# A change to a kernel

A Trainium2 kernel in raw Bass. Each change is traced through the code before it is run; then its result is given, and at the end why.

## The inputs

From the reference program:

~~~python
D_MODEL = 1024
BATCH = 1
SEQ = 256
DEPTH = 2
CTX_LEN = 256
GRID_W = 64
Q_BLOCK = 128
ROPE_THETA = 10000.0
EPS = 1e-6
MLA_HEADS = 6
MLA_Q_RANK = 256
MLA_KV_RANK = 128
MLA_NOPE = 64
MLA_ROPE = 32
MLA_V = 64
MLA_WIDTH = MLA_HEADS * MLA_V
GQA_HEADS = 6
GQA_KV_HEADS = 2
GQA_HEAD_DIM = 64
GQA_WIDTH = GQA_HEADS * GQA_HEAD_DIM
CONV_CH = 256
CONV_K = 31
MIX_WIDTH = MLA_WIDTH + GQA_WIDTH + CONV_CH
L_MLA_KV = 0
L_MLA_KR = L_MLA_KV + MLA_KV_RANK
L_GQA_K = L_MLA_KR + MLA_ROPE
L_GQA_V = L_GQA_K + GQA_KV_HEADS * GQA_HEAD_DIM
KV_COLS = L_GQA_V + GQA_KV_HEADS * GQA_HEAD_DIM
OFF_MLA_Q = 0
OFF_KV = OFF_MLA_Q + MLA_Q_RANK
OFF_GQA_Q = OFF_KV + KV_COLS
OFF_CONV = OFF_GQA_Q + GQA_WIDTH
OFF_GATE = OFF_CONV + 2 * CONV_CH
IN_COLS = OFF_GATE + MIX_WIDTH
N_MIXERS = 3
DA_HEADS = 8
DA_HEAD_DIM = 64
DA_V_DIM = 2 * DA_HEAD_DIM
ROPE_F = DA_HEAD_DIM // 4
FN_GROUPS = 8
FN_GROUP_DIM = D_MODEL // FN_GROUPS
HY_ORDER = 2
HY_EMB = 33
HY_BANDS = (HY_EMB - 1) // 2
def setup_inputs(seed=0):
    out = dict(first_inputs(seed))
    for name, value in second_inputs(seed + 1).items():
        if name != "x":
            out[name + "_2"] = value
    return out
def setup_inputs(seed=0):
    import zlib
    import numpy as np
    out = dict(_drawn_inputs(seed))
    spreads = {}
    factors = {'ctx': 3.001,
     'norm_w': 5.288,
     'b_mod': 4.539,
     'mla_q_norm': 7.526,
     'mla_kv_norm': 8.0,
     'gqa_q_norm': 8.0,
     'gqa_k_norm': 8.0,
     'conv_dw_b': 8.0,
     'conv_ln_w': 8.0,
     'conv_ln_b': 8.0,
     'conv_pw_b': 8.0,
     'norm1_g_2': 8.0,
     'norm2_g_2': 3.69,
     'attn_lq1_2': 5.543,
     'attn_lk1_2': 8.0,
     'attn_subln_g_2': 8.0,
     'fnet_b_o_2': 7.095,
     'final_g_2': 2.839}
    for name, (base, spread) in spreads.items():
        noise = np.random.default_rng([zlib.crc32(name.encode()), seed]).standard_normal(out[name].shape)
        drawn = base * np.exp(spread * noise) if base else spread * noise
        out[name] = __import__('jax').numpy.asarray(drawn.astype(out[name].dtype))
    for name, factor in factors.items():
        out[name] = (out[name] * factor).astype(out[name].dtype)
    return out
~~~

## The kernel

This version passes the check below. Parts that the changes do not touch are left out, as marked.

~~~python
from contextlib import ExitStack
import math
import numpy as np
import concourse.bass as bass
from concourse import mybir
F32 = mybir.dt.float32
F32R = mybir.dt.float32r
I32 = mybir.dt.int32
U32 = mybir.dt.uint32
ALU = mybir.AluOpType
ACT = mybir.ActivationFunctionType
AX_X = mybir.AxisListType.X
P = 128
D = 1024
KT = D // P
LAT = 256
TOK = 512
EPS = 1e-6
GRID_W = 64
THETA = 10000.0
MLA_HEADS, NOPE, ROPE, MLA_V, Q_RANK = 6, 64, 32, 64, 256
QK = NOPE + ROPE
GQA_D = 64
CONV_CH, CONV_K = 256, 31
PAD = CONV_K // 2
ROW = LAT + 2 * PAD
C_Q, C_KV, C_KR, C_GK, C_GV, C_GQ, C_CONV, C_GATE, C_END = 0, 256, 384, 416, 544, 672, 1056, 1568, 2592
UQ_COLS, UKV_COLS = MLA_HEADS * QK, MLA_HEADS * (NOPE + MLA_V)
DA_HEADS = 8
D_FF = 3584
FF_TILES = D_FF // P
EXPERTS = 8
SLOTS = 128
OVER = 3
FAR = 4096.0
LAM_INIT = 0.8 - 0.6 * math.exp(0.0)
SLOT = 4096
RING = 4
FRONT_RING = 3
MOE_RING = 7
HALF = SLOT // 2
HI_RING = 3
FF_CHUNKS = D_FF // 512
R_NORM, R_N1, R_N2, R_FB, R_FINAL, R_FINAL2, R_C, R_BMOD, R_ADA, R_ALL = 0, 2, 4, 6, 7, 8, 9, 13, 19, 31
S_MQ, S_MKV, S_GQ, S_GK, S_DWB, S_LNW, S_LNB, S_PWB, S_SUB, S_ALL = 0, 4, 6, 8, 10, 14, 18, 22, 26, 27
T_ID, T_SEL, T_PART, T_RED, T_EPS, T_FRONT = 0, 128, 136, 137, 142, 160
T_ONES, T_ROT, T_ROT32 = 160, 288, 416
T_COS, T_SIN, T_COS32, T_SIN32 = 448, 704, 960, 1216
T_DFT, T_DFTC, T_DFTS, T_IOTA, T_UPPER, T_ALL = 1472, 1728, 2240, 2752, 3008, 3136
FIRST = [(0, 0), (0, 1)]
FILL = [[(0, 2), (1, 0), (1, 1)], [(1, 2), (2, 0), (2, 1)], [(2, 4), (2, 5), (3, 0), (3, 1), (3, 2)]]
NORM_FILL = {2: [(2, 2)], 3: [(2, 3)], 4: [(3, 3)], 5: [(3, 4)], 6: [(3, 5)]}
# ... lines 53 to 57 left out
    def rotation(n, half):
        r = np.zeros((n, n), np.float32)
        for m in range(n):
            if m % (2 * half) < half:
                r[m + half, m] = -1.0
            else:
                r[m - half, m] = 1.0
        return r
    def angles(n, half):
        tok = np.arange(LAT)
        freqs = (np.float32(THETA) ** (-np.arange(half, dtype=np.float32) / np.float32(half))).astype(np.float32)
        m = np.arange(n)
        pos = np.where((m // (2 * half) % 2 == 0)[:, None], (tok // GRID_W)[None, :], (tok % GRID_W)[None, :])
        ang = pos.astype(np.float32) * freqs[m % half][:, None]
        return np.cos(ang.astype(np.float64)), np.sin(ang.astype(np.float64))
# ... lines 73 to 96 left out
    def __init__(self):
        self.g = 0
    def next(self):
        b, n = self.g % 8, self.g // 8
        self.g += 1
        return b, n
    def skip(self, n):
        self.g += n
def weight_chunks(a):
    def cols(w, c0, c1):
        return [(w[:, c0:c1].rearrange("(k p) n -> p k n", p=P), c1 - c0, 0)]
    def mods(parts):
        out = []
        for m, part in parts:
            w = (a["w_mod"][0], a["w_mod"][1], a["ada_w_2"][0], a["ada_w_2"][1])[m]
            out += [(f"mod{m}.{c}", cols(w, 512 * c, 512 * c + 512)) for c in (2 * part, 2 * part + 1)]
        return out
    def layer(l):
        w = a["w_in"][l]
        small = [(a["mla_w_uq"][l].rearrange("(k p) n -> p k n", p=P), UQ_COLS, 0),
                 (a["mla_w_ukv"][l].rearrange("(k p) n -> p k n", p=P), UKV_COLS, 2 * UQ_COLS)]
        inner = [("in.conv", cols(w, C_CONV, C_GATE)), ("in.q", cols(w, C_Q, C_GK)), ("in.kv", cols(w, C_GK, C_GQ)),
                 ("in.gq", cols(w, C_GQ, C_CONV)), ("in.g0", cols(w, C_GATE, C_GATE + 512)),
                 ("in.g1", cols(w, C_GATE + 512, C_END)), ("pw", cols(a["conv_pw_w"][l], 0, CONV_CH)), ("small", small)]
        return inner, [(f"out{c}", cols(a["w_out"][l], 512 * c, 512 * c + 512)) for c in range(2)]
# ... lines 122 to 134 left out
def build(nc, a, table, out, dumps=None):
# ... lines 136 to 149 left out
    moe_slots = list(range(RING, MOE_RING)) + [slots[i] for i in range(len(chunks) - RING, len(chunks))]
    with ExitStack() as ctx:
        def sb(name, shape, dt=F32):
            return ctx.enter_context(nc.sbuf_tensor(name, shape, dt))
        def sem(name):
            return ctx.enter_context(nc.semaphore(name))
        S_SCRATCH = 21400
        with ExitStack() as under:
            ring, H, modrow, scratch = [under.enter_context(nc.sbuf_tensor(name, shape, F32)) for name, shape in (
                ("ring", [P, RING * SLOT]), ("H", [P, KT, TOK]), ("modrow", [P, 2, 512]), ("scratch", [P, S_SCRATCH]))]
            X = under.enter_context(nc.sbuf_tensor("X", [P, KT, TOK], F32))
# ... lines 161 to 181 left out
        def view(off, *shape, memory=scratch):
            n = int(np.prod(shape))
            assert off + n <= S_SCRATCH, (off, shape)
            v = memory[:, off:off + n]
            if len(shape) == 2:
                return v.rearrange("p (a b) -> p a b", a=shape[0])
            if len(shape) == 3:
                return v.rearrange("p (a b c) -> p a b c", a=shape[0], b=shape[1])
            return v
# ... lines 191 to 194 left out
        QM = view(0, MLA_HEADS, TOK)
        KM = view(3072, MLA_HEADS, TOK)
        QG = view(6144, 3, TOK)
        KG = view(7680, 2, TOK)
        VM = view(8704, 4, MLA_HEADS * MLA_V)
        VG = view(10240, 4, P)
        GATE = view(10752, KT, TOK)
        SQ = [view(4096 + TOK * i, TOK) for i in range(4)] + [view(8704 + TOK * i, TOK) for i in range(3)]
        HHI = view(0, KT, TOK, memory=scratch_r)
        GATE_LO = view(10752, KT, TOK, memory=scratch_r)
        H_HI = H_r[:, :].rearrange("p (k t) -> p k t", k=KT)
        UP = view(14848, 2, 2, ROW)
        UP_FLAT = view(14848, 4 * ROW)
        CONV = view(15992, 2, TOK)
        PR = view(17016, 2, 2, TOK)
        PT = view(19064, 2, 8, P)
        CONV_SQ = view(20088, 2, TOK)
        CQ = view(17016, 2, TOK)
        CKV = view(18040, TOK)
        KR = view(18552, TOK)
        SIG = [view(19064, TOK), view(20088, TOK)]
        ROTS = view(19576, TOK)
        VT = view(19576, TOK)
# ... lines 218 to 226 left out
        HID = view(0, FF_TILES, LAT)
        SI2 = view(FF_TILES * LAT, 2, LAT)
        HID_HI = view(FF_TILES * LAT + 2 * LAT, FF_TILES, LAT, memory=scratch_r)
        HID_LO = view(0, FF_TILES, LAT, memory=scratch_r)
        FF_PARTS = (2 * FF_TILES + 2) * LAT
        HN_LO = H_r[:, :].rearrange("p (k t) -> p k t", k=KT)[:, :, 0:LAT]
        HN_HI = H_r[:, :].rearrange("p (k t) -> p k t", k=KT)[:, :, LAT:TOK]
        FG = view(12288, KT, 2, LAT)
        M0 = (MOE_RING - RING) * SLOT
        H2T = view(M0, 2, D)
        HE = view(M0 + 2048, KT, SLOTS, memory=scratch_r)
        HE_LO = modrow_r[:, :, :]
        PICK = view(M0 + 3072, 2, 2, P)
        PLACE = view(M0 + 3584, LAT, memory=scratch_r)
        slot_gate = sb("slot_gate", [P, 1])
        SIL = cond[:, :, :, :].rearrange("p a b c -> p (a b c)")[:, 0:512]
        HIDDEN = view(M0 + 3840, 512)
        HT = view(M0 + 4352, 2, 4, SLOTS, memory=scratch_r)
        HT_LO = view(M0 + 5376, 2, 4, SLOTS, memory=scratch_r)
        Y_HI, Y_LO = X_r[:, 0:4, LAT:TOK], X_r[:, 4:8, LAT:TOK]
        HI_PARTS = [H_r[:, 0:HALF], H_r[:, HALF:2 * HALF], view(M0 + 6400, HALF, memory=scratch_r)]
        R0 = M0 + 6400 + HALF
        LG = view(R0, 2, 8)
        MX = view(R0 + 16, 2, 8)
        IXF = view(R0 + 48, 2, 8)
        OH1 = view(R0 + 64, 2, 8)
        OH2 = view(R0 + 80, 2, 8)
        MASK = view(R0 + 96, 2, 8)
        GW = view(R0 + 112, 2, 8)
        DIF = view(R0 + 128, 2)
        EXD = view(R0 + 130, 2)
        G1 = view(R0 + 132, 2)
        G2 = view(R0 + 134, 2)
        POSM = view(R0 + 136, 2, 8)
        NMSK = view(R0 + 152, 2, 8)
        OVR = view(R0 + 168, 1)
        RNK = view(R0 + 169, 1)
        SELR = view(R0 + 170, 3)
        LISTF = view(R0 + 173, 32)
        IXU = sb("IXU", [P, 2, 8], U32)
        LIST = sb("LIST", [1, 32], I32)
        bank = [ctx.enter_context(nc.psum_tensor(f"bank{b}", [P, 512], F32)) for b in range(8)]
# ... lines 269 to 278 left out
        weights_landed = [sem(f"weights_landed{s}") for s in range(MOE_RING)]
        weights_used = [sem(f"weights_used{s}") for s in range(MOE_RING)]
# ... lines 281 to 318 left out
        hi_ready = sem("hi_ready")
        lo_ready = sem("lo_ready")
        hi_used = sem("hi_used")
# ... lines 322 to 328 left out
        def queries(l):
            return TOK if l == 0 else LAT
        def streams(n):
            return [(s, s * LAT, (s + 1) * LAT) for s in range(n // LAT)]
# ... lines 333 to 355 left out
        def unit1(l, u):
            per = 4 if l == 0 else 2
            stream = u % per // 2
            return (3, 4, 5, 0, 1, 2)[u // per], stream, u % 2, (TOK, LAT)[stream]
        def norm_params(i):
            return [(TOK, 0, 1, 0, R_NORM), (TOK, 1, 1, 0, R_NORM + 1), (LAT, None, None, None, R_FINAL),
                    (TOK, 2, 1, 0, R_N1), (LAT, 2, 4, 3, R_N2), (LAT, 3, 1, 0, R_N1 + 1),
                    (LAT, 3, 4, 3, R_N2 + 1), (LAT, None, None, None, R_FINAL2)][i]
        def squares(i):
            if i == 5:
                return H[:, :, LAT:TOK]
            return view(6144 if i in (1, 2) else 10752 if i < 5 else 12288, KT, TOK)
        def layer_specs(l):
            nq = queries(l)
            return [([SQ[0][:, 0:nq], SQ[1][:, 0:nq]], 1, 1, nq), ([SQ[2]], 2, 1, TOK),
                    ([SQ[3]], 3, 2, TOK)] + [([SQ[4 + j][:, 0:nq]], 3, 2, nq) for j in range(3)]
        def conv_specs(l):
            nq = queries(l)
            return [([CONV_SQ[:, c, 0:nq] for c in range(2)], 1, 1, nq)]
        TAPS = [(10, 10, 10, 10, 5, 10, 7), (3, 14, 16, 6, 4, 8, 11)]
        def spec_columns(specs):
            at, c = [], 0
            for _, _, nb, n in specs:
                at.append(c)
                c += nb * (n // P)
            return at, c
        def moe_order():
            order = []
            for i in range(FF_CHUNKS):
                order.append(("w1", i))
                order.append(("w3", i))
                if i:
                    order.append(("w2", i - 1))
            return order + [("w2", FF_CHUNKS - 1)]
        def moe_source(kind, e, i):
            w = a[f"moe_{kind}_2"][0]
            if kind == "w2":
                return w[bass.ds(e, 1), 512 * i:512 * i + 512, :].rearrange("e (k p) n -> p (e k) n", p=P)
            return w[bass.ds(e, 1), :, 512 * i:512 * i + 512].rearrange("e (k p) n -> p (e k) n", p=P)
        def moe_slot(s, kind):
            v = ring[:, s * SLOT:(s + 1) * SLOT] if s < RING else scratch[:, (s - RING) * SLOT:(s - RING + 1) * SLOT]
            return v.rearrange("p (k n) -> p k n", k=4 if kind == "w2" else KT)
        def half_chunks():
            return [(2 * c + half, c, kind, i, half) for c, (kind, i) in enumerate(moe_order()) for half in range(2)]
        FF_HALVES = [(f"{w}.{c}", half) for c in range(FF_CHUNKS) for half in range(2) for w in ("w1", "w3")]
        FF_HALVES += [(f"w2.{m}", half) for m in range(KT) for half in range(2)]
        def ff_half(n, memory):
            name, half = FF_HALVES[n]
            s0 = slots[index[name][0]] * SLOT
            if name.startswith("w2"):
                rows = FF_TILES // 2
                return memory[:, s0 + rows * P * half:s0 + rows * P * (half + 1)].rearrange("p (k n) -> p k n", k=rows)
            return memory[:, s0:s0 + SLOT].rearrange("p (k n) -> p k n", k=KT)[:, :, 2 * P * half:2 * P * half + 2 * P]
        def ff_high(n):
            rows, width = (FF_TILES // 2, P) if FF_HALVES[n][0].startswith("w2") else (KT, 2 * P)
            return view(FF_PARTS + n % HI_RING * HALF, rows, width, memory=scratch_r)
        HALVES1 = []
        for l in range(2):
# ... lines 414 to 422 left out
        def raw1(n, memory):
            name, l, c0, c1 = HALVES1[n]
            s0, width = slots[index[name][l]] * SLOT, WIDTH1.get(name, 512)
            w = memory[:, s0:s0 + KT * width].rearrange("p (k n) -> p k n", k=KT)
            return w[:, 4 * c1:4 * c1 + 4, :] if c0 is None else w[:, :, c0:c1]
        def high1(n):
            name, l, c0, c1 = HALVES1[n]
            rows, width = (4, 512) if c0 is None else (KT, c1 - c0)
            o = FRONT_RING * SLOT + n % 2 * HALF
            return ring_r[:, o:o + rows * width].rearrange("p (k n) -> p k n", k=rows)
        SPLIT_BEFORE = SPLIT1 + len(FF_HALVES)
        COMBINED = ((2, 8, 8), (1, 8, 8), (3, 2, 2), (4, 2, 2))
        HALVES = 2 * len(moe_order())
        assert HALVES % HI_RING == 0 and len(moe_order()) % MOE_RING == 0
        def half_slot(h, in_ring, in_scratch):
            s, off = moe_slots[h // 2 % MOE_RING], h % 2 * HALF
            memory, s = (in_ring, s) if s < RING else (in_scratch, s - RING)
            return memory[:, s * SLOT + off:s * SLOT + off + HALF]
        def raw_half(h):
            return half_slot(h, ring, scratch)
        def low_half(h):
            return half_slot(h, ring_r, scratch_r)
        def moe_events():
            events, split = [], 0
            for c, (kind, i) in enumerate(moe_order()):
                while split < min(2 * c + HI_RING + 1, HALVES):
                    events.append(("split", split))
                    split += 1
                    if split == HI_RING:
                        events.append(("gates", 0))
                if kind == "w1":
                    events.append(("silu", i))
                    if i:
                        events.append(("hidden", i - 1))
                if kind == "w3":
                    events.append(("multiply", i))
                if (kind, i) == ("w2", FF_CHUNKS - 2):
                    events.append(("hidden", FF_CHUNKS - 1))
                    events.append(("tokens", 0))
            return events
        used_base = loads + [1] * (MOE_RING - RING)
        landed_base = total + [0] * (MOE_RING - RING)
        OUT = view(M0, 2, D)
        def row(v):
            return v.rearrange("(a d) -> a d", a=1)
# ... lines 468 to 488 left out
        LATE_IN = 16 * len(late_loads)
        @block.sync
        def _(sp):
            sp.dma_start(xin[:, 0:2, :], a["x"][0].rearrange("(t p) d -> p t d", p=P)).then_inc(x_landed, 16)
            sp.dma_start(xin[:, 2:4, :], a["ctx"][0].rearrange("(t p) d -> p t d", p=P)).then_inc(x_landed, 16)
            for i, (_, parts) in enumerate(chunks):
                s = slots[i]
                if earlier[i]:
                    sp.wait_ge(weights_used[s], earlier[i])
                if s == FRONT_RING and earlier[i] == 1:
                    sp.wait_ge(hi_used, len(HALVES1))
                if i == len(FIRST) * 2 + 1:
                    sp.dma_start(tab[:, T_FRONT:T_ALL], table[:, T_FRONT:T_ALL]).then_inc(table_rest_landed, 16)
                    for dst, src in late_loads:
                        sp.dma_start(dst, src).then_inc(late_landed, 16)
                for src, width, off in parts:
                    k = src.shape[1]
                    dst = ring[:, s * SLOT + off:s * SLOT + off + k * width].rearrange("p (k n) -> p k n", k=k)
                    sp.dma_start(dst, src).then_inc(weights_landed[s], 16)
            def pass_loads(e, it):
                for c, (kind, i) in enumerate(moe_order()):
                    s = moe_slots[c % MOE_RING]
                    sp.wait_ge(weights_used[s], it * 3 + (used_base[s] + c // MOE_RING))
                    sp.dma_start(moe_slot(s, kind), moe_source(kind, e, i)).then_inc(weights_landed[s], 16)
            with sp.Fori(0, EXPERTS) as e:
                pass_loads(e, e)
            sp.wait_ge(list_ready, 1)
            extra = sp.value_load(LIST[0:1, 13:14], min_val=0, max_val=OVER)
            with sp.If(extra > 0):
                with sp.Fori(0, extra) as r:
                    expert = sp.value_load(LIST[0:1, bass.ds(r + EXPERTS, 1)], min_val=0, max_val=EXPERTS - 1)
                    pass_loads(expert, r + EXPERTS)
                sp.nop()
        turn_log = {}
        @block.gpsimd
        def _(pool):
            for dst, src in small_loads[1::2]:
                pool.dma_start(dst, src).then_inc(vectors2_landed, 16)
            nc.gpsimd.memset(UP_FLAT, 0.0).then_inc(pads_clear, 1)
        @block.tensor
        def _(pe):
            t = Turns()
            taken_chunks = [0]
            release = []
            counts = {"h": 0, "h hi": 0, "sums": 0, "roots": 0, "mixed": 0, "half": 0}
            def product(out_, w, x_, first, last):
                m = nc.tensor.matmul(out_, w, x_, start=first, stop=last)
                if release and not last:
                    m.then_inc(release.pop(0), 1)
                return m
            def split_product(out_, w, x_, first, last):
                product(out_, w[0], x_[0], first, False)
                product(out_, w[0], x_[1], False, False)
                return product(out_, w[1], x_[0], False, last)
            def start():
                b, n = t.next()
                if n:
                    pe.wait_ge(bank_taken[b], n)
                return b, n
            def group(parts, out_of, paced=None):
                b, _ = start()
                for i, (w, x_) in enumerate(parts):
                    if paced is not None:
                        pe.wait_ge(h_ready, paced + i + 1)
                    m = product(out_of(bank[b]), w, x_, i == 0, i == len(parts) - 1)
                m.then_inc(bank_ready[b], 1)
            def chunk(name, k=KT, width=512, off=0):
                i = taken_chunks[0]
                assert chunks[i][0] == name, (chunks[i][0], name)
                taken_chunks[0] += 1
                pe.wait_ge(weights_landed[slots[i]], landed_at[i])
                s0 = slots[i] * SLOT
                return slots[i], ring[:, s0:s0 + k * width].rearrange("p (k n) -> p k n", k=k)
            def transposes(parts):
                b, _ = start()
                for dst, src, n in parts(bank[b]):
                    m = nc.tensor.transpose(dst, src, ident[0:n, 0:n])
                m.then_inc(bank_ready[b], 1)
# ... lines 567 to 596 left out
            def norm_sums(i):
                n_tok = norm_params(i)[0]
                counts["sums"] += 1
                pe.wait_ge(sums_ready, counts["sums"])
                b, _ = start()
                for tt in range(n_tok // P):
                    last = nc.tensor.matmul(bank[b][:, tt:tt + 1], squares(i)[:, KT - 1, P * tt:P * tt + P],
                                            tab[:, T_RED:T_RED + 1], start=True, stop=True)
                    if release and tt < n_tok // P - 1:
                        last.then_inc(release.pop(0), 1)
                last.then_inc(bank_ready[b], 1)
            def norm(i):
                fill = NORM_FILL.get(i, [])
                for mp in fill:
                    mod_half(mp, 0)
                if i:
                    norm_sums(i)
                for mp in fill:
                    mod_half(mp, 1)
                spread_roots([(None, 0, 1, norm_params(i)[0])])
                for mp in fill:
                    mod_pair("mod second", mp)
            def spread_roots(specs):
                counts["roots"] += 1
                pe.wait_ge(root_ready, counts["roots"])
                for c0, (_, _, nb, n) in zip(spec_columns(specs)[0], specs):
                    b, _ = start()
                    for tt in range(n // P):
                        for h in range(nb):
                            c, m = c0 + nb * tt + h, P // nb
                            last = nc.tensor.matmul(bank[b][m * h:m * h + m, P * tt:P * tt + P],
                                                    root[:, 3, c:c + 1].broadcast_to([P, m]), ident,
                                                    start=True, stop=True)
                    last.then_inc(bank_ready[b], 1)
            def sums_of_squares(specs):
                b, _ = start()
                for c0, (tiles, red, nb, n) in zip(spec_columns(specs)[0], specs):
                    for tt in range(n // P):
                        for k, sq in enumerate(tiles):
                            last = product(bank[b][:, c0 + nb * tt:c0 + nb * tt + nb], sq[:, P * tt:P * tt + P],
                                           tab[:, T_RED + red:T_RED + red + nb], k == 0, k == len(tiles) - 1)
                last.then_inc(bank_ready[b], 1)
            def next_h():
                counts["h"] += KT
                return counts["h"] - KT
            def next_high():
                counts["h hi"] += KT
                return counts["h hi"] - KT
            def open_half(name):
                n = counts["half"]
                assert HALVES1[n][0] == name, (HALVES1[n], name)
                counts["half"] += 1
                if n == 0 or HALVES1[n - 1][:2] != HALVES1[n][:2]:
                    assert chunks[taken_chunks[0]][0] == name
                    taken_chunks[0] += 1
                last = n + 1 == len(HALVES1) or HALVES1[n + 1][:2] != HALVES1[n][:2]
                return n, high1(n), raw1(n, ring_r), slots[index[name][HALVES1[n][1]]] if last else None
            def close_half(slot):
                release.append(hi_used)
                if slot is not None:
                    release.append(weights_used[slot])
            def half_columns(name, tiles, rows=range(KT), high_at=None, low_at=None):
                n, hi, lo, slot = open_half(name)
                pe.wait_ge(hi_ready, n + 1)
                turns = [start()[0] for _ in tiles]
                outs = []
                c = 0
                for b, (width, x_hi, x_lo) in zip(turns, tiles):
# ... lines 665 to 670 left out
                    c += width
                pe.wait_ge(lo_ready, n + 1)
                for b, out_, c, width, x_hi, x_lo in outs:
                    for k in rows:
# ... lines 675 to 681 left out
            def columns(w, c0, width, rhs, out_of=None, paced=None):
                group([(w[:, k, c0:c0 + width], rhs(k)) for k in range(w.shape[1])],
                      out_of or (lambda bk: bk[0:width, 0:rhs(0).shape[-1]]), paced)
            def layer1(l):
                nq = queries(l)
                def tile(width, n):
                    return width, lambda k: HHI[:, k, 0:n], lambda k: H_HI[:, k, 0:n]
# ... lines 689 to 845 left out
            def rotations(src, base, first, number):
                for h in range(first, first + number):
                    rb, rn = q_turns[base + h]
                    pe.wait_ge(bank_taken[rb], rn + 1)
                    group([(rot, src[:, h, 0:LAT])], lambda bk: bk[:, 0:LAT])
# ... lines 851 to 860 left out
            for c in range(2):
                v_first = t.g
                for half in range(2):
                    n, hi, lo, slot = open_half(f"qkv{4 + c}")
                    pe.wait_ge(hi_ready, n + 1)
                    for tt in range(4):
                        if half == 0:
                            start()
                        b, tok = (v_first + tt) % 8, slice(P * tt, P * tt + P)
                        for k in range(4):
                            product(bank[b][:, :], HHI2[:, 4 * half + k, tok], hi[:, k, :], half == 0 and k == 0, False)
                            product(bank[b][:, :], H_HI[:, 4 * half + k, tok], hi[:, k, :], False, False)
                        pe.wait_ge(lo_ready, n + 1)
                        for k in range(4):
                            last = product(bank[b][:, :], HHI2[:, 4 * half + k, tok], lo[:, k, :], False,
# ... lines 876 to 928 left out
            for n, (name, half) in enumerate(FF_HALVES):
                pe.wait_ge(lo_ready, SPLIT1 + n + 1)
                hi, lo = ff_high(n), ff_half(n, ring_r)
                if name.startswith("w2"):
# ... lines 933 to 1017 left out
            passes = pe.value_load(LIST[0:1, 12:13], min_val=EXPERTS, max_val=EXPERTS + OVER)
            def gather(turn, halves=(0, 1)):
                pe.wait_ge(pick_ready, turn)
                for half in halves:
                    pe.wait_ge(pass_taken[5 + half], turn)
                    for k in range(4):
                        for tt in range(2):
                            f = P * (4 * half + k)
                            last = product(bank[5 + half][:, P * k:P * k + P], H2T[:, tt, f:f + P],
                                           PICK[:, 0, tt, :], tt == 0, tt == 1)
                    last.then_inc(pass_ready[5 + half], 1)
            gather(1)
            with pe.Fori(0, passes) as j:
                halves = iter(half_chunks())
                def half_products(kind_, i_, parts, last, by_bank=False):
# ... lines 1033 to 1035 left out
                    hi, lo = [x_.rearrange("p (k n) -> p k n", k=k) for x_ in (HI_PARTS[h % HI_RING], low_half(h))]
                    pe.wait_ge(hi_ready, j * HALVES + (SPLIT_BEFORE + h + 1))
                    for bank_ in ((3, 4) if by_bank else (None,)):
                        these = [q for q in parts if bank_ in (None, q[0])]
                        for b, x_, (row, c0), first in these:
                            product(bank[b][:, :], x_[0], hi[:, row, c0:c0 + 512], first, False)
                            product(bank[b][:, :], x_[1], hi[:, row, c0:c0 + 512], False, False)
                        pe.wait_ge(lo_ready, j * HALVES + (SPLIT_BEFORE + h + 1))
                        for n_, (b, x_, (row, c0), _) in enumerate(these):
                            ends = last and b not in [q[0] for q in these[n_ + 1:]]
# ... lines 1046 to 1048 left out
                    release.append(hi_used)
                def up(b, kind, i):
                    for half in range(2):
                        ks = range(4 * half, 4 * half + 4)
                        half_products(kind, i, [(b, (HE[:, kk, :], HE_LO[:, kk, :]), (kk % 4, 0), kk == 0)
                                                for kk in ks], half == 1)
                    release.append(weights_used[moe_slots[at[kind, i] % MOE_RING]])
# ... lines 1056 to 1116 left out
        def _(act):
# ... lines 1118 to 1120 left out
            def link(ins):
                chained[0] += 1
                ins.then_inc(act_chain, 1)
                act.wait_ge(act_chain, chained[0])
# ... lines 1125 to 1127 left out
            def take(func, dst, src, b, n, **kw):
                act.wait_ge(bank_ready[b], n + 1)
                nc.scalar.activation(dst, src, func, **kw).then_inc(bank_taken[b], 1)
            def mix_high(k, t0, t1, b, n):
                act.wait_ge(bank_taken[b], n + 1)
                nc.scalar.activation(H_HI[:, k, t0:t1], GATE[:, k, t0:t1], ACT.Copy).then_inc(mix_hi, 1)
            def copy_and_square(dst, dsq, src, b, n):
                act.wait_ge(bank_ready[b], n + 1)
                nc.scalar.activation(dst, src, ACT.Copy)
                nc.scalar.activation(dsq, src, ACT.Square).then_inc(bank_taken[b], 1)
            def mod_step(what, mc):
                b, n = t.next()
                if what == "mod first":
                    take(ACT.Copy, modrow[:, 0, :], bank[b][:, :], b, n)
            def seed(columns):
                b, n = t.next()
                act.wait_ge(bank_ready[b], n + 1)
                nc.scalar.activation(root[:, 1, 0:columns], bank[b][:, 0:columns], ACT.Abs_reciprocal_sqrt,
                                     bias=tab[:, T_EPS:T_EPS + 1]).then_inc(seed_ready, 1)
            def square(i, k, written):
                n_tok = norm_params(i)[0]
                if written:
                    act.wait_ge(bank_taken[written[k][0]], written[k][1] + 1)
                nc.scalar.activation(squares(i)[:, k, 0:n_tok], X[:, k, 0:n_tok], ACT.Square).then_inc(squares_ready, 1)
            def norm_squares(i, written, ahead):
                for k in range(KT - 1 if i == 5 else 0, KT):
                    ahead(k)
                    square(i, k, written)
                seed(norm_params(i)[0] // P)
            def norm(i, written, ahead=lambda k: None, after_seed=lambda: None):
# ... lines 1158 to 1169 left out
                for k in range(KT):
# ... lines 1171 to 1180 left out
                    for s, t0, t1 in streams(n_tok):
                        last = nc.scalar.activation((H if split is None else split)[:, k, t0:t1], H[:, k, t0:t1],
                                                    ACT.Identity, bias=mod[m][:, shift * KT + k, s:s + 1])
                    last.then_inc(h_ready if split is None else h_hi_ready, 1)
            def x_tiles():
                return [t.next() for _ in range(KT)]
            def split1(n):
                name, l, _, _ = HALVES1[n]
                i = index[name][l]
                act.wait_ge(weights_landed[slots[i]], landed_at[i])
                if n >= 2:
                    act.wait_ge(hi_used, n - 1)
                else:
                    act.wait_ge(weights_used[FRONT_RING], 1)
                nc.scalar.activation(high1(n), raw1(n, ring), ACT.Copy).then_inc(hi_ready, 1)
            def ff_split(n):
                i = index[FF_HALVES[n][0]][0]
                act.wait_ge(weights_landed[slots[i]], landed_at[i])
                if n >= HI_RING:
                    act.wait_ge(hi_used, SPLIT1 + n - HI_RING + 1)
                nc.scalar.activation(ff_high(n), ff_half(n, ring), ACT.Copy).then_inc(hi_ready, 1)
            def hidden_high(pair):
                if pair >= 0:
                    for i in range(2 * pair, 2 * pair + 2):
                        nc.scalar.activation(HID_HI[:, i, :], HID[:, i, :], ACT.Copy).then_inc(hidden_hi_ready, 1)
            def layer1(l):
                nq = queries(l)
# ... lines 1208 to 1235 left out
                def gates(half):
                    for j in (2 * half, 2 * half + 1):
                        b, n = t.next()
                        take(ACT.Silu, GATE[:, j, 0:nq], bank[b][:, 0:nq], b, n)
# ... lines 1240 to 1319 left out
            def next_halves(l):
                def ahead(k):
                    if k in ((0, 2, 4), (0, 2))[l]:
                        split1(LAYER1 * l + OUT1 + 2 + k // 2)
                return ahead, lambda: split1(LAYER1 + 1) if l == 0 else None
# ... lines 1325 to 1392 left out
            for n, (name, half) in enumerate(FF_HALVES):
# ... lines 1394 to 1405 left out
                elif half:
                    ff_x.append(t.next())
                if n + HI_RING < len(FF_HALVES):
                    ff_split(n + HI_RING)
                if name.startswith("w2") and half and len(ff_x) > 1:
                    square(5, len(ff_x) - 2, ff_x)
            norm(5, ff_x)
            for g in range(KT):
                b, n = t.next()
                if g % 2 == 0:
                    take(ACT.Copy, FG[:, g, :, :], bank[b][:, :].rearrange("p (t d) -> p t d", t=2), b, n)
            for g in range(KT):
                b, n = t.next()
                if g % 2 == 0:
                    take(ACT.Copy, H[:, g, 0:LAT], bank[b][:, 0:LAT], b, n)
            norm(6, x_tiles())
            b, n = t.next()
            take(ACT.Copy, HIDDEN[:, 0:LAT], bank[b][:, 0:LAT], b, n)
            t.skip(2)
            for i in range(4):
                b, n = t.next()
                take(ACT.Copy, H2T[:, i // 2, 512 * (i % 2):512 * (i % 2) + 512], bank[b][:, :], b, n)
                if i == 1:
                    act.wait_ge(diff_ready, 1)
                    nc.scalar.activation(EXD, DIF, ACT.Exp).then_inc(expdiff_ready, 1)
            t.skip(2 + 1 + 1 + 1)
            act.wait_ge(list_ready, 1)
            passes = act.value_load(LIST[0:1, 12:13], min_val=EXPERTS, max_val=EXPERTS + OVER)
            def tokens_high(turn, halves=(0, 1)):
                for half in halves:
                    act.wait_ge(pass_ready[5 + half], turn)
                    nc.scalar.activation(HE[:, 4 * half:4 * half + 4, :],
                                         bank[5 + half][:, :].rearrange("p (k s) -> p k s", k=4),
                                         ACT.Copy).then_inc(tokens_hi_ready, 1)
            tokens_high(1)
            with act.Fori(0, passes) as j:
                for what, i in moe_events():
                    if what == "split":
                        if i % 2 == 0:
                            s, turn = moe_slots[i // 2 % MOE_RING], i // 2 // MOE_RING
                            act.wait_ge(weights_landed[s], j * 48 + (landed_base[s] + 16 * (turn + 1)))
                        act.wait_ge(hi_used, j * HALVES + (SPLIT_BEFORE + i + 1))
                        nc.scalar.activation(HI_PARTS[i % HI_RING], raw_half(i), ACT.Copy)\
                            .then_inc(hi_ready, 1)
                    elif what == "tokens":
                        tokens_high(j + 2, (0,))
                    elif what == "silu":
                        act.wait_ge(pass_ready[0], j * 7 + (i + 1))
                        act.wait_ge(pass_taken[1], j * 8 + (i + 1))
                        nc.scalar.activation(SIL, bank[0][:, :], ACT.Silu).then_inc(pass_taken[0], 1)
                    elif what == "hidden":
                        act.wait_ge(pass_ready[2], j * 8 + (i + 1))
                        nc.scalar.activation(HT[:, i % 2, :, :],
                                             bank[2][:, :].rearrange("p (k s) -> p k s", k=4),
                                             ACT.Copy).then_inc(hidden_hi_ready, 1)
                for half in range(2):
                    act.wait_ge(pass_ready[3 + half], j * 2 + 1)
                    nc.scalar.activation(Y_HI[:, 2 * half:2 * half + 2, :],
                                         bank[3 + half][:, :].rearrange("p (a b) -> p a b", a=2), ACT.Identity,
                                         scale=slot_gate[:, 0:1]).then_inc(y_hi_ready, 1)
                tokens_high(j + 2, (1,))
            act.wait_ge(moe_added, 1)
            norm(7, None)
            for i in range(4):
                b, n = t.next()
                if i % 2 == 0:
                    take(ACT.Copy, OUT[:, i // 2, 0:512], bank[b][:, :], b, n)
            for g in range(t.g - 4, t.g):
                act.wait_ge(bank_taken[g % 8], g // 8 + 1)
# ... lines 1475 to 1478 left out
        def _(dve):
# ... lines 1480 to 1484 left out
            def link(ins):
                chained[0] += 1
                ins.then_inc(dve_chain, 1)
                dve.wait_ge(dve_chain, chained[0])
            def ready():
                b, n = t.next()
                dve.wait_ge(bank_ready[b], n + 1)
                return b, n
            def written(b, n):
                dve.wait_ge(bank_taken[b], n + 1)
            def bcast(x_, shape, axis):
                return x_.unsqueeze(axis).broadcast_to(shape)
            def mod_step(what, mc):
                if what == "mod first":
                    t.skip(1)
                    return
                m, part = mc
                mod_add(m, part, t.next())
            def mod_add(m, part, turn):
                b, n = turn
                dve.wait_ge(bank_ready[b], n + 1)
                r = R_BMOD + 3 * m + part if m < 2 else R_ADA + 6 * (m - 2) + part
                halves = "p (i j) s -> p i j s"
                v.tensor_tensor(mod[m][:, KT * part:KT * part + KT, :].rearrange(halves, i=2),
                                bank[b][:, 0:16].rearrange("p (j i s) -> p i j s", j=4, i=2),
                                bcast(vec[:, :, r], [P, KT, 2], 2).rearrange(halves, i=2), ALU.add)\
                    .then_inc(bank_taken[b], 1)
                mod_last[m] = (b, n)
            def roots(columns):
                y, p_, r = (root[:, i, 0:columns] for i in range(1, 4))
                b, n = ready()
                counts["roots"] += 1
                dve.wait_ge(seed_ready, counts["roots"])
                link(v.scalar_tensor_tensor(p_, y, -0.5, y, ALU.mult, ALU.mult))
                v.scalar_tensor_tensor(p_, bank[b][:, 0:columns], EPS, p_, ALU.add, ALU.mult).then_inc(bank_taken[b], 1)
                written(b, n)
                v.scalar_tensor_tensor(r, p_, 1.5, y, ALU.add, ALU.mult).then_inc(root_ready, 1)
            def add_squares(i, k):
                if k < 1:
                    return
                n_tok = norm_params(i)[0]
                dve.wait_ge(squares_ready, KT * i + k + 1)
                total = v.tensor_tensor(squares(i)[:, k, 0:n_tok], squares(i)[:, k, 0:n_tok],
                                        squares(i)[:, k - 1, 0:n_tok], ALU.add)
                if k < KT - 1:
                    link(total)
                else:
                    total.then_inc(sums_ready, 1)
            def norm(i, x_written):
# ... lines 1534 to 1549 left out
                def low_h(k):
                    dve.wait_ge(h_hi_ready, counts["h hi"] + k + 1)
                    v.scalar_tensor_tensor(HN_LO[:, k, :], H[:, k, 0:LAT], mod[m][:, 3 * KT + k, 0:1],
                                           HN_HI[:, k, :].bitcast(F32), ALU.add, ALU.subtract).then_inc(h_ready, 1)
                for k in range(KT):
                    if x_written:
# ... lines 1556 to 1602 left out
            def low1(n):
                dve.wait_ge(hi_ready, n + 1)
                v.tensor_tensor(raw1(n, ring_r), raw1(n, ring), high1(n).bitcast(F32), ALU.subtract)\
                    .then_inc(lo_ready, 1)
            def mix_low(count, k, t0, t1):
                dve.wait_ge(mix_hi, count)
                v.tensor_tensor(GATE_LO[:, k, t0:t1], GATE[:, k, t0:t1], H_HI[:, k, t0:t1].bitcast(F32), ALU.subtract)\
                    .then_inc(mix_lo, 1)
            def ff_low(n):
                if n < len(FF_HALVES):
                    dve.wait_ge(hi_ready, SPLIT1 + n + 1)
                    v.tensor_tensor(ff_half(n, ring_r), ff_half(n, ring), ff_high(n).bitcast(F32), ALU.subtract)\
                        .then_inc(lo_ready, 1)
            def hidden_low(pair):
                if pair >= 0:
                    for i in range(2 * pair, 2 * pair + 2):
                        dve.wait_ge(hidden_hi_ready, i + 1)
                        v.tensor_tensor(HID_LO[:, i, :], HID[:, i, :], HID_HI[:, i, :].bitcast(F32), ALU.subtract)\
                            .then_inc(hidden_lo_ready, 1)
            def rotate(x_, rotated, c_, s_, tmp_, b):
                if counts["rope"]:
                    dve.wait_ge(rope_ready, counts["rope"])
                counts["rope"] += 1
                v.tensor_tensor(tmp_, rotated, s_, ALU.mult).then_inc(bank_taken[b], 1)
                link(v.tensor_tensor(x_, x_, c_, ALU.mult))
                return v.tensor_tensor(x_, x_, tmp_, ALU.add)
            def row_max(u, turns, keys):
                for i, (b, n) in enumerate(turns):
                    dve.wait_ge(bank_ready[b], n + 1)
                    v.tensor_reduce(nmax[:, u % 2, i:i + 1], bank[b][:, 0:keys], AX_X, ALU.max, negate=True)\
                        .then_inc(max_ready, 1)
# ... lines 1634 to 1765 left out
                def lows(k):
                    if k in ((2, 4, 6), (2, 4))[l]:
                        low1(first + OUT1 + 1 + k // 2)
# ... lines 1769 to 1805 left out
            def rotations(dst, first, number):
                for h in range(first, first + number):
                    b, n = ready()
                    rotate(dst[:, h, 0:LAT], bank[b][:, 0:LAT], cos, sin, ROTS2[:, 0:LAT], b).then_inc(rope_ready, 1)
# ... lines 1810 to 1874 left out
            def down_lows(k):
                if k:
                    ff_low(len(ups) + 2 * k + HI_RING - 1)
                ff_low(len(ups) + 2 * k + HI_RING)
# ... lines 1879 to 1903 left out
            for tt in range(2):
                b, n = ready()
                v.tensor_copy(LG[:, tt, :], bank[b][:, 0:EXPERTS]).then_inc(bank_taken[b], 1)
            t.skip(4)
            written(b, n)
            v.max(MX[:, 0, :], LG[:, 0, :])
            link(v.max(MX[:, 1, :], LG[:, 1, :]))
            v.tensor_tensor(DIF, MX[:, :, 1], MX[:, :, 0], ALU.subtract).then_inc(diff_ready, 1)
            v.max_index(IXU[:, 0, :], MX[:, 0, :], LG[:, 0, :])
            link(v.max_index(IXU[:, 1, :], MX[:, 1, :], LG[:, 1, :]))
# ... lines 1914 to 1936 left out
            b, n = ready()
            v.tensor_scalar(OVR[0:EXPERTS, :], bank[b][0:EXPERTS, 0:1], float(SLOTS), None, ALU.is_gt)\
                .then_inc(bank_taken[b], 1)
            b, n = ready()
            v.tensor_copy(RNK[0:EXPERTS, :], bank[b][0:EXPERTS, 0:1]).then_inc(bank_taken[b], 1)
            written(b, n)
            v.tensor_scalar(SELR[0:EXPERTS, :], iota[0:EXPERTS, 0:OVER], RNK[0:EXPERTS, :], OVR[0:EXPERTS, :],
                            ALU.is_equal, ALU.mult).then_inc(sel_ready, 1)
            link(v.memset(LISTF[0:1, :], 0.0))
            v.tensor_copy(LISTF[0:1, 0:EXPERTS], iota[0:1, 0:EXPERTS])
            v.memset(LISTF[0:1, 16 + EXPERTS:16 + EXPERTS + OVER], float(SLOTS))
            b, n = ready()
            v.tensor_copy(LISTF[0:1, EXPERTS:EXPERTS + OVER], bank[b][0:1, 0:OVER])
            v.tensor_scalar(LISTF[0:1, 12:13], bank[b][0:1, 3:4], float(EXPERTS), None, ALU.add)
            v.tensor_copy(LISTF[0:1, 13:14], bank[b][0:1, 3:4]).then_inc(bank_taken[b], 1)
            written(b, n)
            v.tensor_copy(LIST[:, :], LISTF[0:1, :]).then_inc(list_ready, 1)
            dve.wait_ge(list_ready, 1)
            passes = dve.value_load(LIST[0:1, 12:13], min_val=EXPERTS, max_val=EXPERTS + OVER)
            def pick(e, off):
                for tt in range(2):
                    col = POSM[:, tt, bass.ds(e, 1)]
                    v.tensor_scalar(PICK[:, 0, tt, :], tab[:, bass.ds(off + T_IOTA, P)], col, None, ALU.is_equal)
                    last = v.tensor_scalar(PICK[:, 1, tt, :], tab[:, bass.ds(off + T_IOTA, P)], col,
                                           GW[:, tt, bass.ds(e, 1)], ALU.is_equal, ALU.mult)
                last.then_inc(pick_ready, 1)
            def tokens_low(turn, halves=(0, 1)):
                for half in halves:
                    dve.wait_ge(tokens_hi_ready, turn * 2 + (half - 1))
                    ks = slice(4 * half, 4 * half + 4)
                    v.tensor_tensor(HE_LO[:, ks, :], bank[5 + half][:, :].rearrange("p (k s) -> p k s", k=4),
                                    HE[:, ks, :].bitcast(F32), ALU.subtract).then_inc(pass_taken[5 + half], 1)
            pick(0, 0)
            tokens_low(1)
            with dve.Fori(0, passes) as j:
                for what, i in moe_events():
                    if what == "split":
                        dve.wait_ge(hi_ready, j * HALVES + (SPLIT_BEFORE + i + 1))
                        v.tensor_tensor(low_half(i), raw_half(i), HI_PARTS[i % HI_RING].bitcast(F32),
                                        ALU.subtract).then_inc(lo_ready, 1)
                    elif what == "tokens":
                        tokens_low(j + 2, (0,))
                    elif what == "gates":
                        dve.wait_ge(pass_ready[7], j + 1)
                        v.tensor_copy(slot_gate[:, :], bank[7][:, LAT:LAT + 1])
                        v.tensor_copy(PLACE, bank[7][:, 0:LAT]).then_inc(pass_taken[7], 1)
                        e = dve.value_load(LIST[0:1, bass.ds(j + 1, 1)], min_val=0, max_val=EXPERTS - 1)
                        off = dve.value_load(LIST[0:1, bass.ds(j + 17, 1)], min_val=0, max_val=SLOTS)
                        pick(e, off)
                    elif what == "multiply":
                        dve.wait_ge(pass_ready[1], j * 8 + (i + 1))
                        dve.wait_ge(pass_taken[0], j * 7 + (i + 2))
                        v.tensor_tensor(HIDDEN, SIL, bank[1][:, :], ALU.mult).then_inc(pass_taken[1], 1)
                    elif what == "hidden":
                        dve.wait_ge(hidden_hi_ready, j * 7 + (FF_TILES + i + 1))
                        v.tensor_tensor(HT_LO[:, i % 2, :, :],
                                        bank[2][:, :].rearrange("p (k s) -> p k s", k=4),
                                        HT[:, i % 2, :, :].bitcast(F32), ALU.subtract).then_inc(pass_taken[2], 1)
                for half in range(2):
                    dve.wait_ge(y_hi_ready, j * 2 + (half + 1))
                    v.scalar_tensor_tensor(Y_LO[:, 2 * half:2 * half + 2, :],
                                           bank[3 + half][:, :].rearrange("p (a b) -> p a b", a=2), slot_gate[:, 0:1],
                                           Y_HI[:, 2 * half:2 * half + 2, :].bitcast(F32), ALU.mult, ALU.subtract)\
                        .then_inc(pass_taken[3 + half], 1)
                tokens_low(j + 2, (1,))
# ... lines 2002 to 2020 left out
_INS = ['x', 'c', 'ctx', 'c_ctx', 'norm_w', 'w_mod', 'b_mod', 'w_in', 'mla_q_norm', 'mla_w_uq', 'mla_kv_norm',
# ... lines 2022 to 2026 left out
def kernel(**inputs):
# ... lines 2028 to 2031 left out
    for name in _INS:
        arr = np.ascontiguousarray(inputs[name])
        arrays[f"in_{name}"] = arr
        aps[name] = nc.dram_tensor(f"in_{name}", arr.shape, mybir.dt.from_np(arr.dtype), kind="ExternalInput").ap()
    arrays["in_table"] = constant_table()
    table = nc.dram_tensor("in_table", (P, T_ALL), F32, kind="ExternalInput").ap()
    out = nc.dram_tensor("out_0", (1, LAT, D), F32, kind="ExternalOutput").ap()
# ... lines 2039 to 2042 left out
~~~

## The check

Each version is built for the chip and then run in the instruction-level simulator with its race detector on. The run must end, and the outputs must be finite and agree with the reference within bounds. A version can fail by a data race, a semaphore race, a deadlock, NaN or inf, wrong values, a read of memory that it has not written, or a refusal by the build. The simulator fills memory that was never written with NaN and refuses most reads of bytes that still belong to an earlier tile.

## Change 1, to the kernel above

~~~diff
--- before.py
+++ after.py
@@ -443,9 +443,9 @@
         def low_half(h):
             return half_slot(h, ring_r, scratch_r)
         def moe_events():
-            events, split = [], 0
+            events, split = [], 1
             for c, (kind, i) in enumerate(moe_order()):
-                while split < min(2 * c + HI_RING + 1, HALVES):
+                while split < min(2 * c + HI_RING + 1, HALVES + 1):
                     events.append(("split", split))
                     split += 1
                     if split == HI_RING:
@@ -519,6 +519,10 @@
                     expert = sp.value_load(LIST[0:1, bass.ds(r + EXPERTS, 1)], min_val=0, max_val=EXPERTS - 1)
                     pass_loads(expert, r + EXPERTS)
                 sp.nop()
+            n_passes = sp.value_load(LIST[0:1, 12:13], min_val=EXPERTS, max_val=EXPERTS + OVER)
+            sp.wait_ge(weights_used[moe_slots[0]], n_passes * 3 + used_base[moe_slots[0]])
+            kind, i = moe_order()[0]
+            sp.dma_start(moe_slot(moe_slots[0], kind), moe_source(kind, 0, i)).then_inc(weights_landed[moe_slots[0]], 16)
         turn_log = {}
         @block.gpsimd
         def _(pool):
@@ -1438,15 +1442,17 @@
                                          bank[5 + half][:, :].rearrange("p (k s) -> p k s", k=4),
                                          ACT.Copy).then_inc(tokens_hi_ready, 1)
             tokens_high(1)
+            def split_high(j, i):
+                if i % 2 == 0:
+                    s, turn = moe_slots[i // 2 % MOE_RING], i // 2 // MOE_RING
+                    act.wait_ge(weights_landed[s], j * 48 + (landed_base[s] + 16 * (turn + 1)))
+                act.wait_ge(hi_used, j * HALVES + (SPLIT_BEFORE + i + 1))
+                nc.scalar.activation(HI_PARTS[i % HI_RING], raw_half(i), ACT.Copy).then_inc(hi_ready, 1)
+            split_high(0, 0)
             with act.Fori(0, passes) as j:
                 for what, i in moe_events():
                     if what == "split":
-                        if i % 2 == 0:
-                            s, turn = moe_slots[i // 2 % MOE_RING], i // 2 // MOE_RING
-                            act.wait_ge(weights_landed[s], j * 48 + (landed_base[s] + 16 * (turn + 1)))
-                        act.wait_ge(hi_used, j * HALVES + (SPLIT_BEFORE + i + 1))
-                        nc.scalar.activation(HI_PARTS[i % HI_RING], raw_half(i), ACT.Copy)\
-                            .then_inc(hi_ready, 1)
+                        split_high(j, i)
                     elif what == "tokens":
                         tokens_high(j + 2, (0,))
                     elif what == "silu":
@@ -1968,12 +1974,15 @@
                                     HE[:, ks, :].bitcast(F32), ALU.subtract).then_inc(pass_taken[5 + half], 1)
             pick(0, 0)
             tokens_low(1)
+            def split_low(j, i):
+                dve.wait_ge(hi_ready, j * HALVES + (SPLIT_BEFORE + i + 1))
+                v.tensor_tensor(low_half(i), raw_half(i), HI_PARTS[i % HI_RING].bitcast(F32),
+                                ALU.subtract).then_inc(lo_ready, 1)
+            split_low(0, 0)
             with dve.Fori(0, passes) as j:
                 for what, i in moe_events():
                     if what == "split":
-                        dve.wait_ge(hi_ready, j * HALVES + (SPLIT_BEFORE + i + 1))
-                        v.tensor_tensor(low_half(i), raw_half(i), HI_PARTS[i % HI_RING].bitcast(F32),
-                                        ALU.subtract).then_inc(lo_ready, 1)
+                        split_low(j, i)
                     elif what == "tokens":
                         tokens_low(j + 2, (0,))
                     elif what == "gates":
~~~

### Trace

1. The diff, hunk by hunk.
- `moe_events`: `split` starts at 1 and may reach `HALVES` = 42, so a pass emits splits 1..42 instead of 0..41. Touches the event order on ACT and DVE.
- SP tail: one more DMA of ("w1", 0), expert 0, into `moe_slots[0]`, after a wait on `weights_used`; adds 16 to `weights_landed`.
- ACT: the split body becomes `split_high(j, i)`; `split_high(0, 0)` is issued before the loop. Touches `HI_PARTS`, `raw_half`, `weights_landed`, `hi_used`, `hi_ready`.
- DVE: likewise `split_low(j, i)`, with `split_low(0, 0)` before the loop. Touches `low_half`, `raw_half`, `HI_PARTS`, `hi_ready`, `lo_ready`.

2. Numbers. `moe_order()` has 21 chunks: c0 w1.0, c1 w3.0, c2 w1.1, c3 w3.1, c4 w2.0, ..., c17 w1.6, c18 w3.6, c19 w2.5, c20 w2.6. `HALVES` = 42, three chunks a slot a pass. `moe_slots` = [4, 5, 6, four ring slots]. Slot 4 is `scratch[:, 0:4096]`, with `used_base[4]` = 1 and `landed_base[4]` = 0. Write S for `SPLIT_BEFORE` and N for the pass count.

3. Event order. At c0 the limit is min(4, 43) = 4: splits 1, 2, then `split == HI_RING` adds "gates", then split 3, then silu 0. The old order differs only by split 0 in front; "gates" still appears once. At c10 the limit is 24 in both versions. At c19 the limit is 42 in both. At c20 the old limit stayed 42; the new one is min(44, 43) = 43, so split 42 is emitted. Since "hidden 6" and "tokens" belong to c19, split 42 is the last event, just ahead of `for half in range(2): act.wait_ge(pass_ready[3 + half], j * 2 + 1)`.

4. Does split 42 of trip j equal split 0 of trip j+1? Slot: `moe_slots[21 % 7]` = 4, offset 0, turn 21 // 7 = 3. Landed wait: 48j + 16·4 = 48(j+1) + 16, the value for split 0 of trip j+1. `hi_used` wait: 42j + S + 43 = 42(j+1) + S + 1, the same again. Buffer: 42 % 3 = 0, `HI_PARTS[0]`. DVE waits `hi_ready` ≥ 42j + S + 43. All four match.

5. `hi_ready` and `lo_ready` counts. The prologue brings each to S+1. Trip 0 adds 42, to S+43; trip j ends at S + 42(j+1) + 1. PE waits `j * HALVES + (SPLIT_BEFORE + h + 1)` for half h, which is still the increment of that very split, because each semaphore has one producer in unchanged order. One increment is left over after the last trip, and no printed line waits past it.

6. What does the `hi_used` wait mean? In `ff_split` the wait is `SPLIT1 + n - HI_RING + 1`, while the MoE wait has no `- HI_RING`. With PE alone reaching S before the loop, split 0 could never see S+1, yet the passing code runs; so the counter stands at S+3 at loop entry, by increments in omitted lines (parts of `half_products` and lines 933–1017, 1056–1116 are left out). Split i thus waits for the release of half i−3, the last user of its buffer. Split 42 needs the release of half 39.

7. Can the prologue splits block? They use the waits that old trip 0 began with, and nothing is issued between them and the loop entry on either engine. Their position in the streams is unchanged, apart from crossing the loop header.

8. Can split 42 deadlock on `hi_used`? Half 39 is the second half of c19. `release.append(hi_used)` defers the increment to the next non-last `product`, which lies in half 40 (c20) or earlier. Half 40 needs `hi_ready` of split 40, hidden 6 high and low, and these events all precede split 42 on ACT and DVE. The bank 3/4 outputs that ACT handles after split 42 belong to c20's end and are not needed by half 40.

9. Can it deadlock on `weights_landed[4]` ≥ 48j + 64? For j < N−1 this is SP's first load of pass j+1, waiting `weights_used[4]` ≥ 3(j+1) + 1, met by the release of c14, early in trip j. Before it, SP issues c15..c20 of pass j, which need releases of c8..c13. None depends on the end of the trip. At j = 7 with extras, SP first waits `list_ready`, already set before the loops began. For j = N−1 the new tail DMA supplies it: the wait 3N + 1 is reached at c14's release in the last trip, and landed goes 48N → 48N + 16, exactly ACT's value. SP's `value_load` of `LIST[0:1, 12:13]` follows `sp.wait_ge(list_ready, 1)`; the value is 8 + extras, equal to the passes SP loaded.

10. Semaphore ambiguity on `weights_landed[4]`? The tail DMA is issued after c14's release, which follows PE's wait on c14's splits, which followed c14's landing. One DMA on `weights_landed[4]` is in flight at a time, as the Trainium skill's page "DMA: Bandwidth & Descriptors" asks.

11. Memory of the extra load and split in the last trip. The DMA writes `scratch[:, 0:4096]` after PE's release of c14, which sits behind `lo_ready`, hence behind the ACT and DVE accesses of c14. ACT reads the first 2048 elements after the landed wait, so the bytes are written. It writes `HI_PARTS[0]` = `H_r[:, 0:2048]` after half 39's release; DVE's read for split 39 precedes that through `lo_ready`. DVE then rewrites `scratch[:, 0:2048]` in place after `hi_ready`.

12. Do those late writes race with the code after the loop? `norm(7)` uses `squares(7)` at 12288 and up, and `OUT = view(M0, 2, D)` at 12288, clear of 0..4096. `norm(7)` writes H, which `H_r` probably aliases. In the last trip ACT's write to `H_r` is followed by DVE's wait on `hi_ready`, then DVE's read. DVE later issues the `Y_LO` ops and `tokens_low`, whose `pass_taken` increments come behind that read. ACT waits `act.wait_ge(moe_added, 1)` before `norm(7, None)`, and DVE's own H writes need `bank_ready` from the roots chain, which runs through ACT's squares. The increment of `moe_added` and the H writes of `norm` are left out. The printed chain places H's rewrite far behind split 42.

13. Same-engine neighbours. On ACT split 42 sits between `tokens_high` (writes HE) and the `Y_HI` writes; on DVE between `tokens_low` (writes `HE_LO`) and `Y_LO`. The bytes are disjoint. The instructions and operands are the old ones, now with a plain integer j = 0 in the prologue; `moe_source(kind, 0, i)` passes a constant to `bass.ds`. No memory is added. The tail DMA completes before the end, since ACT waits on its full count.

14. Weighing. Counts, slots and buffers of the rotated split match, and no wait cycle appears. The riskiest new access is the last trip's write of `HI_PARTS[0]` and DVE's read of it, ahead of `norm(7)` reusing H; it is closed by `act.wait_ge(hi_used, j * HALVES + (SPLIT_BEFORE + i + 1))` before and `act.wait_ge(moe_added, 1)` after. The remaining doubt lies in omitted lines. The version is expected to pass.

Verdict before the run: it passes the check (chance of passing: 82 in 100).

### Result

The version passed the check.

## Why change 1 passed

A near version read memory that it had not written, or went out of bounds:

~~~text
RuntimeError: Attempt to read data for sbuf tensor scratch (id: 9) accessed memory that's potentially conflicting with
  - scratch_r (line 153, 
~~~

From that version to this one:

~~~diff
--- before.py
+++ after.py
@@ -522,5 +522,6 @@
             n_passes = sp.value_load(LIST[0:1, 12:13], min_val=EXPERTS, max_val=EXPERTS + OVER)
             sp.wait_ge(weights_used[moe_slots[0]], n_passes * 3 + used_base[moe_slots[0]])
-            sp.sem_inc(weights_landed[moe_slots[0]], 16)
+            kind, i = moe_order()[0]
+            sp.dma_start(moe_slot(moe_slots[0], kind), moe_source(kind, 0, i)).then_inc(weights_landed[moe_slots[0]], 16)
         turn_log = {}
         @block.gpsimd
~~~

The rotation makes the last trip issue split 42, which is split 0 of a pass that never runs. ACT's `split_high` reads `raw_half(42)`, `scratch[:, 0:2048]` in slot `moe_slots[0]` = 4, under the name `scratch`. Splits 28 and 29 (chunk 14) of the same trip had rewritten `scratch[:, 0:4096]` through `low_half`, under the name `scratch_r`. The tail `sp.dma_start(moe_slot(moe_slots[0], kind), ...)` keeps this right: after the wait `n_passes * 3 + used_base[...]` it writes the slot again under `scratch`, and its 16 lift `weights_landed[4]` from 48N to 48N + 16 for N passes, the value ACT waits for.

The near version had `sp.sem_inc(weights_landed[moe_slots[0]], 16)` there. The wait was met, but nothing wrote the slot, so the bytes still belonged to `scratch_r`; the message says so: a read of `scratch` "potentially conflicting with" `scratch_r`. The instruction is not named; likely it is this `ACT.Copy`. The same read in earlier trips is protected by the DMA in `pass_loads`.

The deciding rule comes from the message: the simulator refuses most reads, under one tensor name, of bytes last written under another. On the chip (not run) the near version's read would likely be harmless, since no printed line uses split 42's result.

The trace in hindsight. One phrase is false: step 9 puts the release of c14 "early in trip j", but c14 is the fifteenth of 21 chunks. The release still comes before split 42, so the step's conclusion stands. Steps 4, 9 and 11 decided it: split 42 matches the next split 0, and the tail DMA supplies both count and bytes. Step 11 said "the bytes are written" without noting that `low_half` had left them under `scratch_r`; step 14 therefore ranked `HI_PARTS[0]` riskiest, while the near run failed on reading `scratch`. Step 6 inferred `hi_used` = `SPLIT_BEFORE` + 3 by increments in left-out lines, step 8 rested on the left-out lines of `half_products` and of PE's loop, and step 12 guessed that `H_r` aliases H and where `moe_added` is raised. The pass settles these for the simulator: no deadlock, no race with `norm(7)`.

To carry over. When a loop is rotated so that its last trip runs one stage of a pass that never follows, check who last wrote the bytes that stage reads and under which tensor name; a bare semaphore increment meets the wait but writes nothing.
